# A change to a kernel

A Trainium2 kernel in Tile. Each change is traced through the code before it is run; then its result is given, and at the end why.

## The inputs

From the reference program:

~~~python
D_MODEL = 1024
BATCH = 1
SEQ = 2048
DEPTH = 1
DEC_BATCH = 8
DEC_SEQ = 1
PAST_LEN = 16384
PAGE_SIZE = 128
HEAD_DIM = 64
N_HEADS = D_MODEL // HEAD_DIM
D_RWKV = N_HEADS * HEAD_DIM
D_CONV = D_MODEL // 2
CONV_W = 31
LORA_DECAY = 64
LORA_ICLR = 64
RMS_EPS = 1e-6
GN_EPS = 64e-5
LN_EPS = 1e-5
N_SHIFT = 4 * D_RWKV + LORA_DECAY + LORA_ICLR
N_IN = N_SHIFT + 2 * D_CONV + D_CONV + 2 * D_MODEL
kernel_name = "rwkv7_conformer_gated_parallel_step"
_first_inputs = setup_inputs
_narrow_inputs = setup_inputs
~~~

The reference program's inputs, by name, type and shape:

~~~text
x_prompt: float32 [1, 2048, 1024]
x_sample: float32 [8, 1, 1024]
state_shift: float32 [1, 8, 1024]
state_wkv: float32 [1, 8, 16, 64, 64]
state_conv: float32 [1, 8, 30, 512]
norm_pre_g: float32 [1, 1024]
w_in: float32 [1, 1024, 7808]
mu_shift: float32 [1, 4224]
decay_w0: float32 [1, 1024]
decay_w2: float32 [1, 64, 1024]
iclr_a0: float32 [1, 1024]
iclr_a2: float32 [1, 64, 1024]
k_k: float32 [1, 1024]
k_a: float32 [1, 1024]
r_k: float32 [1, 16, 64]
gn_g: float32 [1, 1024]
gn_b: float32 [1, 1024]
conv_glu_b: float32 [1, 1024]
conv_w: float32 [1, 31, 512]
conv_b: float32 [1, 512]
ln_c_g: float32 [1, 512]
ln_c_b: float32 [1, 512]
w_branch_r: float32 [1, 1024, 1024]
w_branch_c: float32 [1, 512, 1024]
w_out: float32 [1, 1024, 1024]
norm_post_g: float32 [1, 1024]
~~~

## The kernel

This version passes the check below. Parts that the changes do not touch are left out, as marked.

~~~python
from contextlib import ExitStack, contextmanager, nullcontext
import concourse.bass as bass
import concourse.tile as tile
from concourse import mybir
from concourse._compat import with_exitstack
from concourse.masks import make_identity
F32 = mybir.dt.float32
F32R = mybir.dt.float32r
AF = mybir.ActivationFunctionType
ALU = mybir.AluOpType
AX = mybir.AxisListType
MARK = lambda s: None
LD, LT = 1000, 0
RJ = 3
HPW, HPS, HPG, HPU, HPZ = 1000, 1000, 1000, 1000, 1000
LN_EXP_SET = 6
DECAY = 0.6065306597126334
@with_exitstack
def rwkv7_conformer_step(
    ctx: ExitStack,
    tc: tile.TileContext,
    x_prompt, x_sample, state_shift, state_wkv, state_conv, norm_pre_g, norm_post_g,
    w_in, w_lora, x_cols, w_branch_r, w_branch_c, w_out, vecs, conv_w,
    y_prompt, y_sample, nshift_p, nwkv_p, nconv_p, nshift_s, nwkv_s, nconv_s,
):
    nc = tc.nc
    T, D = x_prompt.shape[1:]
    BS = 512
    NB = T // BS
    NS = x_sample.shape[0]
    DC = D // 2
    KT = D // 128
    HP = D // 128
    CT = DC // 128
    NTAP = 31
    C = 64
    ES = (slice(0, 64), slice(64, 128))
    NC = BS // C
    N_SHIFT = 4 * D + 128
    HB = BS // 2
    PW = HB + NS
    WX = 2 * PW
    SB = 1
    assert NB > 1
    RMS_EPS, GN_EPS, LN_EPS = 1e-6, 64e-5, 1e-5
    nc.scalar.add_instruction(
        mybir.InstLoadActFuncSet(
            name=nc.get_next_instruction_name(), engine=mybir.EngineType.Activation,
            ins=[], outs=[], act_func_set_id=LN_EXP_SET,
        )
    )
    const = ctx.enter_context(tc.tile_pool(name="const", bufs=1))
    sb = ctx.enter_context(tc.tile_pool(name="sb", bufs=1))
    PS = bass.MemoryType.PSUM
    pg = ctx.enter_context(tc.tile_pool(name="pg", bufs=2, space=PS))
    pxa = ctx.enter_context(tc.tile_pool(name="pxa", bufs=1, space=PS))
    pxb = ctx.enter_context(tc.tile_pool(name="pxb", bufs=1, space=PS))
    pc = ctx.enter_context(tc.tile_pool(name="pc", bufs=1, space=PS))
    py = ctx.enter_context(tc.tile_pool(name="py", bufs=1, space=PS))
    BUFS = dict(x=2, w=5, wraw=3, ar=2, sc=4, bkt=4, raw=6, tmp=4, gt=1, keep=4, orr=8, et=4, u=1,
                xv=2, us=2, sd=2)
    dram = ctx.enter_context(tc.tile_pool(name="dram", bufs=1, space=bass.MemoryType.DRAM))
    def pa():
        return pxa.tile([128, 512], F32, name="pa")
    def pb():
        return pxb.tile([128, 512], F32, name="pb")
    def pyt():
        return py.tile([128, 512], F32, name="py")
    def new(shape, tag, dt=F32):
        return sb.tile(shape, dt, name=tag, tag=tag, bufs=BUFS.get(tag, 1))
    def act(out, in_, func, scale=1.0, bias=0.0, accum_out=None):
        kw = {} if accum_out is None else dict(accum_out=accum_out)
        return nc.scalar.activation(out=out, in_=in_, func=func, scale=scale, bias=bias, **kw)
    def cp(out, in_):
        return act(out, in_, AF.Copy)
    def tt(out, a, b, op):
        return nc.vector.tensor_tensor(out=out, in0=a, in1=b, op=op)
    def mul(out, a, b):
        return tt(out, a, b, ALU.mult)
    def stt(out, a, s, b, op0, op1):
        return nc.vector.scalar_tensor_tensor(out=out, in0=a, scalar=s, in1=b, op0=op0, op1=op1)
    def vcp(out, in_):
        return nc.vector.tensor_copy(out=out, in_=in_)
    def mm(out, lhsT, rhs, start=True, stop=True):
        return nc.tensor.matmul(out=out, lhsT=lhsT, rhs=rhs, start=start, stop=stop)
    def f32(ap):
        return ap.bitcast(F32)
    def sigmoid(t, in_, nscale=-1.0, nbias=0.0):
        act(t, in_, AF.Exp, scale=nscale, bias=nbias)
        act(t, t, AF.Ln, bias=1.0)
        act(t, t, AF.Exp, scale=-1.0)
    def rsqrt(t, in_, eps, scale=1.0):
        act(t, in_, AF.Ln, scale=scale, bias=eps)
        act(t, t, AF.Exp, scale=-0.5)
    def split(dst_hi, dst_lo, src):
        cp(dst_hi, src)
        tt(dst_lo, src, f32(dst_hi), ALU.subtract)
    def load_split(w, src):
        with tc.high_priority(HPW):
            raw = new(w.shape[0:1] + w.shape[2:], "wraw")
            nc.sync.dma_start(out=raw, in_=src)
            split(w[:, 0], w[:, 1], raw)
    ident = const.tile([128, 128], F32, name="ident")
    make_identity(nc, ident)
    def cmem(shape, v, name):
        t = const.tile(shape, F32, name=name)
        nc.gpsimd.memset(t, v)
        return t
    eps_rms = cmem([128, 1], RMS_EPS, "eps_rms")
    eps_gn = cmem([128, 1], GN_EPS, "eps_gn")
    eps_ln = cmem([128, 1], LN_EPS, "eps_ln")
    eps_kk = cmem([128, 1], 1e-12, "eps_kk")
    ones_b = cmem([128, 128], 0.0, "ones_b")
    avg_c = cmem([128, 128], 1.0 / DC, "avg_c")
    cent = const.tile([128, 128], F32, name="cent")
    for e in range(2):
        s = slice(e * 64, e * 64 + 64)
        nc.gpsimd.memset(ones_b[s, s], 1.0)
    stt(cent, ones_b, -1.0 / 64, ident, ALU.mult, ALU.add)
    maskw = cmem([128, 128], 1.0, "maskw")
    for e in range(2):
# ... lines 122 to 125 left out
    scanm = const.tile([128, NC, C], mybir.dt.bfloat16, name="scanm")
    nc.gpsimd.memset(scanm, 1.0)
    nc.gpsimd.memset(scanm[:, :, 0:1], 0.0)
    eye_z = const.tile([128, 8, 32], F32, name="eye_z")
# ... lines 130 to 136 left out
    grp = const.tile([128, 4], F32, name="grp")
    nc.vector.tensor_reduce(out=grp, in_=ident.rearrange("p (c d) -> p d c", d=4),
                            axis=AX.X, op=ALU.add)
    for d in range(4):
        src = eye_s.rearrange("p (i d) t -> p d i t", d=4)[:, d]
        if d == 0:
            nc.vector.tensor_scalar(out=eye_z, in0=src, scalar1=grp[:, 0:1], scalar2=None, op0=ALU.mult)
        else:
            stt(eye_z, src, grp[:, d:d + 1], eye_z, ALU.mult, ALU.add)
    par_p = const.tile([128, 2], F32, name="par_p")
    nc.vector.tensor_reduce(out=par_p, in_=ident.rearrange("p (c d) -> p d c", d=2),
                            axis=AX.X, op=ALU.add)
    par_c = const.tile([128, 2], F32, name="par_c")
    nc.vector.tensor_reduce(out=par_c, in_=ident.rearrange("p (d c) -> p d c", d=2),
                            axis=AX.X, op=ALU.add)
    sel_p = const.tile([128, 64], F32, name="sel_p")
    nc.vector.tensor_reduce(out=sel_p, in_=ident.rearrange("p (c d) -> p c d", d=2),
                            axis=AX.X, op=ALU.add)
    id2 = const.tile([128, 64], F32, name="id2")
    tt(id2, ident[:, 0:64], ident[:, 64:128], ALU.add)
    place, nrow = {}, 0
    for name, _, n in _VECS:
        place[name] = (nrow, n)
        nrow += n
    rows = new([128, 128], "sc")
    nc.sync.dma_start(out=rows[0:nrow, :], in_=vecs)
    crow = new([128, 128], "sc")
# ... lines 164 to 168 left out
    prm = const.tile([128, nrow], F32, name="prm")
    vcp(prm, ps[:, 0:nrow])
    cw = const.tile([128, NTAP * CT], F32, name="cw")
    vcp(cw, ps[:, 128:128 + NTAP * CT])
    def pv(name, i=None):
        r, n = place[name]
        return prm[:, r:r + n] if i is None else prm[:, r + i:r + i + 1]
    def derived(name, src, m, a):
        t = const.tile([128, src.shape[1]], F32, name=name)
        nc.vector.tensor_scalar(out=t, in0=src, scalar1=m, scalar2=a, op0=ALU.mult, op1=ALU.add)
        return t
# ... lines 180 to 186 left out
    zbuf = [const.tile([128, NC, C], F32, name=f"zbuf{i}") for i in range(2)]
# ... lines 188 to 190 left out
    state = const.tile([128, HP, C], F32, name="state")
    nc.gpsimd.memset(state, 0.0)
    ep = const.tile([128, NC, C + 1], F32, name="ep")
    nc.gpsimd.memset(ep[:, :, 0:1], 1.0)
    hist = const.tile([128, CT, NTAP - 1], F32, name="hist")
    nc.gpsimd.memset(hist, 0.0)
    carry = const.tile([128, 33], F32, name="carry")
    sraw = const.tile([128, 2, 33, NS], F32, name="sraw")
    sconv = const.tile([128, 3 * CT, NS], F32, name="sconv")
    gate_s = const.tile([128, 2 * KT, NS], F32, name="gate_s")
    mg_s = const.tile([128, 2, KT, NS], F32R, name="mg_s")
    o_s = const.tile([128, HP, NS], F32, name="o_s")
    oc_s = const.tile([128, CT, NS], F32, name="oc_s")
    class View:
        pass
    def wload(src):
        tiles = []
        for h in range(src.shape[0]):
            w = new([128, 2, 4, 128], "w", F32R)
            load_split(w, src[h])
            tiles.append(w)
        return tiles
    FT, MTP, GTP, GM = 6, 6, 6, (3, 6)
# ... lines 214 to 216 left out
    UT = 2
    DW = (2, 1, 2, 1, 2, 1, 1, 0)
    PASSES = ((0, 0), (0, 1), (1, 0))
    def gemm(specs):
        views = []
        tl, j = None, 0
        for src, rhs, w2 in specs:
            ws = wload(src)
            v = View()
            if w2:
                tl = pg.tile([128, 2, 512], F32, name="pg")
                outs = [(tl[:, 0, 0:PW], slice(0, PW)), (tl[:, 1, 0:w2], slice(PW, PW + w2))]
                v.p, v.s = tl[:, :, 0:HB], tl[:, :, HB:PW]
            else:
                if j % 2 == 0:
                    tl = pg.tile([128, 2, 512], F32, name="pg")
                v.p, v.both = tl[:, j % 2, :], tl
                outs = [(v.p, slice(0, BS))]
                j += 1
            n = 4 * len(ws)
            for o, sl in outs:
                for kt in range(n):
                    for pi, (wp, ap) in enumerate(PASSES):
                        mm(o, ws[kt // 4][:, wp, kt % 4, :], rhs(kt, ap)[:, sl],
                           start=(kt == 0 and pi == 0), stop=(kt == n - 1 and pi == 2))
            views.append(v)
        return views
    def width(b):
        return WX if b == SB else BS
    def two(cond, t):
        return t.rearrange("p (i t) -> p i t", i=2) if cond else t
    def wide(cond, t):
        return t.rearrange("p (i t) -> p i t", i=2)[:, :, 0:HB] if cond else t
    def shift(b, v, q, dst):
        with tc.high_priority(HPS):
            shift_(b, v, q, dst)
    def shift_(b, v, q, dst):
# ... lines 254 to 265 left out
        if b < NB - 1:
            vcp(carry[:, q:q + 1], last)
    def stat(pool, mat, src):
        ps = pool()
        mm(ps[:, 0:src.shape[1]], mat, src)
        return ps[:, 0:src.shape[1]]
    def rms(src, n, junk_tag, shape):
        junk = new(shape, junk_tag)
        ss = const.tile([128, 1], F32, name="ss", bufs=4)
        act(junk[0:n], src[0:n], AF.Square, accum_out=ss[0:n])
        rstd = const.tile([128, 1], F32, name="rstd", bufs=4)
        rsqrt(rstd[0:n], ss[0:n], eps_rms[0:n], scale=1.0 / D)
        return rstd
    rms_d = [dram.tile([4, 128], F32, name=f"rms{b}") for b in range(NB)]
    def stage_rms(b):
        MARK(f"A{b}")
        rs = const.tile([128, 4], F32, name="rs4", bufs=2)
        for t in range(4):
            xt = new([128, D], "orr")
            r0 = b * BS + t * 128
            nc.sync.dma_start(out=xt, in_=x_prompt[0, r0:r0 + 128, :])
            ss = const.tile([128, 1], F32, name="ss", bufs=4)
            act(xt, xt, AF.Square, accum_out=ss)
            rsqrt(rs[:, t:t + 1], ss, eps_rms, scale=1.0 / D)
        rb = new([128, BS], "rb")
        if b == 0:
            dg = new([128, 4, 128], "tmp")
            ps = pyt()
            for t in range(4):
                nc.vector.tensor_scalar(out=dg[:, t], in0=ident, scalar1=rs[:, t:t + 1], scalar2=None, op0=ALU.mult)
                mm(ps[:, t * 128:t * 128 + 128], avg_c, dg[:, t])
            act(rb, ps, AF.Copy, scale=float(DC))
        else:
            nc.sync.dma_start(out=rms_d[b].rearrange("t p -> p t"), in_=rs)
            nc.sync.dma_start(out=rb, in_=rms_d[b].rearrange("t p -> (t p)").unsqueeze(0).to_broadcast([128, BS]))
        return rb
    def stage_a(b, rb):
        MARK(f"A{b}")
        wd = b == 0
        ht = new([128, 2, KT, WX if wd else BS], "ht", F32R)
        for k2 in range(KT // 2):
            xt = new([128, 2, BS], "x" if b else "orr")
            for i in range(2):
                kt = 2 * k2 + i
                nc.sync.dma_start(out=xt[:, i], in_=x_cols[kt, :, b * BS:b * BS + BS])
                stt(xt[:, i], xt[:, i], pv("npre", kt), rb, ALU.mult, ALU.mult)
                split(wide(wd, ht[:, 0, kt]), wide(wd, ht[:, 1, kt]), two(wd, xt[:, i]))
        if wd:
            gb = new([128, D], "orr")
            nc.sync.dma_start(out=gb[0:NS + 1], in_=norm_pre_g[0:1, :].to_broadcast([NS + 1, D]))
            xs = new([128, D], "orr")
            nc.sync.dma_start(out=xs[0:NS], in_=x_sample[:, 0, :])
            nc.sync.dma_start(out=xs[NS:NS + 1], in_=x_prompt[0, T - 1:T, :])
            sh = new([128, D], "orr")
            nc.sync.dma_start(out=sh[0:NS], in_=state_shift[0])
            rstd = rms(xs, NS + 1, "orr", [128, D])
            h9 = new([128, D], "orr")
            n1 = NS + 1
            stt(h9[0:n1], xs[0:n1], rstd[0:n1], gb[0:n1], ALU.mult, ALU.mult)
            nc.scalar.dma_start(out=nshift_s[0], in_=h9[0:NS])
            nc.scalar.dma_start(out=nshift_p[0], in_=h9[NS:NS + 1])
            ps = pa()
            psv = ps[:, 0:KT * 2 * NS].rearrange("p (k i s) -> p k i s", k=KT, i=2)
            for kt in range(KT):
                for i, src in enumerate((h9, sh)):
                    nc.tensor.transpose(out=psv[:, kt, i, :], in_=src[0:NS, kt * 128:kt * 128 + 128],
                                        identity=ident[0:NS, 0:NS])
            hv = ht.rearrange("p h k (i t) -> p h k i t", i=2)[:, :, :, :, HB:PW]
            split(hv[:, 0], hv[:, 1], psv)
        return ht
    def win(c0):
        return w_in[c0 // 128]
    def hspec(b, ht, c0):
        return (win(c0), lambda kt, part: ht[:, part, kt, :], PW if b == 0 else None)
    def tanh_rows(x):
        a = x[0:64]
        act(a, a, AF.Exp, scale=2.0)
        act(a, a, AF.Ln, bias=1.0)
        act(a, a, AF.Exp, scale=-1.0)
        nc.vector.tensor_scalar(out=a, in0=a, scalar1=-2.0, scalar2=1.0, op0=ALU.mult, op1=ALU.add)
    def stage_lora(b, ht):
        MARK(f"L{b}")
        (v,) = gemm([hspec(b, ht, 4 * D)])
        xl = new([128, BS], "tmp")
        shift(b, v, 32, xl)
        tanh_rows(xl)
        tw = new([128, 2, BS], "tw", F32R)
        for i, es in enumerate(ES):
            split(tw[es, i], tw[ES[1 - i], i], xl[es])
        return tw
    @contextmanager
    def later(n):
        p = tc.cur_priority
        tc.cur_priority = p + n
        yield
        tc.cur_priority -= n
    count = [0]
    chains = []
    def SDOP(out, in_, d):
        act(out, in_, AF.Copy, scale=d)
    UCP = vcp
    VCP = (cp, cp)
    def behind(ins):
        return nullcontext() if ins is None else tc.issue_after(ins)
    def unit_in(b, j, ht):
        c0 = j * 128
        MARK(f"g{b}.{j}")
        vr, vk = gemm([hspec(b, ht, c0), hspec(b, ht, D + c0)])
        R = new([128, BS], "raw")
        K = new([128, BS], "raw")
        shift(b, vr, j, R)
        shift(b, vk, 8 + j, K)
        vv, vz = gemm([hspec(b, ht, 2 * D + c0), hspec(b, ht, 3 * D + c0)])
        V = new([128, BS], "raw")
        Zr = new([128, BS], "raw")
        shift(b, vv, 16 + j, V)
        shift(b, vz, 24 + j, Zr)
        return R, K, V, Zr
    def unit(b, j, tw, ins):
        u = count[0]
        count[0] += 1
        c0 = j * 128
        R, K, V, Zr = ins
        MARK(f"pre{b}.{j}")
        w2 = new([128, 3, 128], "w2", F32R)
        w2r = new([128, 2, 128], "wraw")
        nc.sync.dma_start(out=w2r, in_=w_lora[j])
        cp(w2[:, 0:2], w2r)
        for i, es in enumerate(ES):
            tt(w2[es, 2], w2r[es, i], f32(w2[es, i]), ALU.subtract)
        def lora(i):
            ps = pa()
            mm(ps, w2[:, i], tw[:, i], stop=False)
            mm(ps, w2[ES[i], 2], tw[ES[i], i], start=False)
            return ps
        sw = new([128, BS], "tmp")
        sigmoid(sw, lora(0), nbias=nw0[:, j:j + 1])
        ic = new([128, BS], "tmp")
        sigmoid(ic, lora(1), nbias=na0[:, j:j + 1])
        nc.vector.tensor_tensor_scan(out=sw, data0=scanm.rearrange("p c t -> p (c t)"), data1=sw,
                                     initial=0.0, op0=ALU.mult, op1=ALU.add)
        em = new([128, BS], "tmp")
        act(em, sw, AF.Exp, scale=DECAY)
        c3 = lambda t: t.rearrange("p (c t) -> p c t", c=NC)
        act(ep[:, :, 1:C + 1], c3(sw), AF.Exp, scale=-DECAY)
        dk = const.tile([128, NC], F32, name="dk", bufs=2)
        vcp(dk, ep[:, :, C])
        kkn = new([128, BS], "tmp")
        act(kkn, K, AF.Square, scale=pv("kk", j))
        rsqrt(kkn, stat(pa, ones_b, kkn), eps_kk)
        stt(kkn, K, pv("kk", j), kkn, ALU.mult, ALU.mult)
        ar = new([128, NC, 2, C], "ar")
        stt(ar[:, :, 0, :], c3(kkn), -1.0, ep[:, :, 0:C], ALU.mult, ALU.mult)
        mul(kkn, kkn, ic)
        bk = new([128, NC, 3, C], "bk")
        mul(bk[:, :, 0, :], c3(kkn), c3(em))
        cp(bk[64:128, :, 2, :], bk[64:128, :, 0, :])
        act(ic, ic, AF.Identity, scale=pv("ka", j), bias=omka[:, j:j + 1])
        mul(K, K, ic)
        mul(bk[:, :, 1, :], c3(K), c3(em))
        mul(ar[:, :, 1, :], c3(R), ep[:, :, 1:C + 1])
        stt(R, R, pv("rk", j), K, ALU.mult, ALU.mult)
        bonv = new([128, BS], "keep")
        mul(bonv, stat(pa, ones_b, R), V)
        sz = new([128, BS], "keep")
        sigmoid(sz, Zr)
        mul(sz, sz, Zr)
        pull(UT)
        MARK(f"sc{b}.{j}")
        ps = pb()
        with behind(chains[-2] if len(chains) > 1 else None):
            for c2 in range(NC // 2):
                nc.tensor.transpose(out=ps[:, c2 * 128:c2 * 128 + 128], in_=V[:, c2 * 128:c2 * 128 + 128],
                                    identity=ident)
        xv = new([128, NC, 2, C], "xv")
        xvp = xv.rearrange("p (c i) e v -> p c i e v", i=2)
        psv = ps.rearrange("p (c e v) -> p c e v", e=2, v=C)
        for e in range(2):
            for i in range(2):
                VCP[e == i](xvp[ES[1 - e], :, i, e, :], psv[ES[i], :, e, :])
        W = [new([128, 4, 2, 128], "sc") for _ in range(2)]
        for hf in range(2):
            for e, es in enumerate(ES):
                ps = pa()
                for i in range(4):
                    c = hf * 4 + i
                    mm(ps[:, i * 128:i * 128 + 128], bk[es, c, e:e + 2].rearrange("p a t -> p (a t)"),
                       ar[es, c].rearrange("p a t -> p (a t)"))
                cp(W[hf][:, :, e, :], ps.rearrange("p (c t) -> p c t", t=128))
            for es in ES:
                blk = W[hf][es].rearrange("p c e (q t) -> p (c e) q t", q=2)
                nc.gpsimd.affine_select(out=blk, in_=blk, pattern=[[0, 8], [1, 2], [1, 64]],
                                        compare_op=ALU.is_ge, fill=0.0, base=-1, channel_multiplier=-1)
        bkt = [new([128, NC, C], "bkt") for _ in range(2)]
        for hf in range(2):
            cs = slice(hf * 4, hf * 4 + 4)
            ps = pa()
            for i in range(4):
                nc.tensor.transpose(out=ps[:, i * 128:i * 128 + 128],
                                    in_=bk[:, hf * 4 + i, 0:2].rearrange("p a t -> p (a t)"), identity=ident)
            psv = ps.rearrange("p (c e n) -> p c e n", e=2, n=C)
            cp(bkt[0][:, cs], psv[:, :, 0, :])
            for e, es in enumerate(ES):
                cp(bkt[1][es, cs], psv[ES[1 - e], :, 1, :])
        pull(UT)
        MARK(f"inv{b}.{j}")
        pr = new([128, 8, 2, 32], "gd")
        gd = pr.rearrange("p a b c -> p (a b c)")[:, 0:256].rearrange("p (c j) -> p c j", j=32)
        for hf in range(2):
            for q in range(4):
                qs, h = slice(q * 32, q * 32 + 32), q % 2
                cp(gd[qs, hf * 4:hf * 4 + 4, :], W[hf][qs, :, q // 2, h * 32:h * 32 + 32])
        gp = new([128, 32, 32], "gp")
        gpf = gp.rearrange("p a b -> p (a b)")
        nc.vector.transpose(out=gp, in_=gd.rearrange("p c j -> p j c").unsqueeze(3).to_broadcast([128, 32, NC, 4]))
        nc.vector.memset(gpf[:, 0:1024:33], 1.0)
        zr = new([128, 8, 32], "zr")
# ... lines 483 to 486 left out
        for t in range(0, 32, 2):
            n, w = t // 4 + 1, t + 2
            if t:
                mul(pr[:, 0:n, :, 0:w], zr[:, 0:n, 0:w].unsqueeze(2).to_broadcast([128, n, 2, w]),
                    gp[:, t:t + 2, 0:w].unsqueeze(1).to_broadcast([128, n, 2, w]))
                nc.vector.tensor_reduce(out=zr[:, 0:n, t:t + 2], in_=pr[:, 0:n, :, 0:w], axis=AX.X, op=ALU.add)
            stt(zr[:, 0:n, t + 1:t + 2], zr[:, 0:n, t:t + 1], sub[:, t // 2:t // 2 + 1], zr[:, 0:n, t + 1:t + 2],
                ALU.mult, ALU.add)
        zt = gd
        nc.vector.transpose(out=zt.rearrange("p c (i d) -> p i c d", d=4), in_=zr)
# ... lines 497 to 501 left out
        hi = [slice(e * 64 + 32, e * 64 + 64) for e in range(2)]
        ps = pb()
        for c in range(NC):
            for e in range(2):
                mm(ps[hi[e], c * 32:c * 32 + 32], W[c // 4][lo[e], c % 4, e, 32:64], zt[lo[e], c, :])
        pt = gpf[:, 0:NC * 32]
        for e in range(2):
            cp(pt[hi[e]], ps[hi[e], 0:NC * 32])
        ps = pb()
        for c in range(NC):
            for e in range(2):
                mm(ps[lo[e], c * 32:c * 32 + 32], pt[hi[e], c * 32:c * 32 + 32], zv[hi[e], c, 32:64])
        for e in range(2):
            cp(zv[lo[e], :, 32:64], ps[lo[e], 0:NC * 32].rearrange("p (c t) -> p c t", t=32))
        for hf in range(2):
            for e, es in enumerate(ES):
                cp(W[hf][es, :, e, 0:64], ar[es, hf * 4:hf * 4 + 4, 0, :])
        pull(UT)
        MARK(f"ch{b}.{j}")
        def head(c, e):
            return xv[ES[e], c, e, :]
        for e, es in enumerate(ES):
            cp(head(0, e), state[es, j, :])
        yps = pyt()
        for c in range(NC):
            Wc = W[c // 4][:, c % 4]
            pu = pc.tile([128, C], F32, name="pc")
            for e, es in enumerate(ES):
                mm(pu[es], Wc[:, e, 0:64], xv[:, c, e, :])
            us = new([128, C], "us")
            cp(us, pu)
            sd = new([128, C], "sd")
            for e, es in enumerate(ES):
                SDOP(sd[es], head(c, e), dk[es, c:c + 1])
            for e, es in enumerate(ES):
                mm(yps[es, c * C:c * C + C], head(c, e), ar[es, c, 1, :], stop=False)
            pu = pc.tile([128, C], F32, name="pc")
            for e, es in enumerate(ES):
                mm(pu[es], zv[es, c, :], us[es])
            cp(head(c, 0), pu[ES[0]])
            UCP(head(c, 1), pu[ES[1]])
            pu = pc.tile([128, C], F32, name="pc")
            for e, es in enumerate(ES):
                last = mm(pu[es], bkt[e][:, c, :], xv[:, c, e, :])
            for e, es in enumerate(ES):
                mm(yps[es, c * C:c * C + C], xv[:, c, e, :], Wc[:, e, 64:128], start=False)
            if c == NC - 1:
                stt(state[:, j, :], pu, dk[:, c:c + 1], sd, ALU.mult, ALU.add)
            else:
                for e, es in enumerate(ES):
                    stt(head(c + 1, e), pu[es], dk[es, c:c + 1], sd[es], ALU.mult, ALU.add)
        chains.append(last.ins)
        MARK(f"gn{b}.{j}")
        ys = new([128, BS], "gt")
        cp(ys, yps)
        pcen = stat(pyt, cent, ys)
        act(ys, pcen, AF.Square)
        rsqrt(ys, stat(pb, ones_b, ys), eps_gn, scale=1.0 / 64)
        mul(ys, pcen, ys)
        stt(ys, ys, pv("gng", j), bonv, ALU.mult, ALU.add)
        stt(ys, ys, pv("gnb", j), sz, ALU.add, ALU.mult)
        wd = b == SB
        o = new([128, 2, width(b)], "orr", F32R)
        split(wide(wd, o[:, 0]), wide(wd, o[:, 1]), two(wd, ys))
        return o
    taps = []
    def pull(n):
        with later(LT):
            while n and taps:
                if next(taps[0], None) is None:
                    taps.pop(0)
                else:
                    n -= 1
    def conv_taps(ub, acc, ct):
        nc.vector.tensor_scalar(out=acc, in0=ub[:, 0:BS], scalar1=cw[:, ct:ct + 1], scalar2=pv("convb", ct),
                                op0=ALU.mult, op1=ALU.add)
        yield True
        for tap in range(1, NTAP):
            k = tap * CT + ct
            stt(acc, ub[:, tap:tap + BS], cw[:, k:k + 1], acc, ALU.mult, ALU.add)
            yield True
    def glu(b, ht, ct):
        MARK(f"E{b}")
        while taps:
            pull(1)
        va, vb = gemm([hspec(b, ht, N_SHIFT + ct * 128), hspec(b, ht, N_SHIFT + DC + ct * 128)])
        with tc.high_priority(HPU):
            sg = new([128, BS], "tmp")
            sigmoid(two(b == 0, sg), vb.p, nbias=nglu[:, CT + ct:CT + ct + 1])
            ub = new([128, NTAP - 1 + BS], "u")
            vcp(ub[:, 0:NTAP - 1], hist[:, ct, :])
            stt(two(b == 0, ub[:, NTAP - 1:]), va.p, pv("glub", ct), two(b == 0, sg), ALU.add, ALU.mult)
        if b == 0:
            vcp(sconv[:, ct, :], va.s[:, 0, :])
            vcp(sconv[:, CT + ct, :], vb.s[:, 0, :])
        vcp(hist[:, ct, :], ub[:, BS:BS + NTAP - 1])
        acc = new([128, BS], "et")
        taps.append(conv_taps(ub, acc, ct))
        return acc
    def conv_norm(b, cs):
        MARK(f"E{b}")
        ps = pa()
        for ct in range(CT):
            mm(ps, avg_c, cs[ct], start=(ct == 0), stop=(ct == CT - 1))
        for ct in range(CT):
            tt(cs[ct], cs[ct], ps, ALU.subtract)
        ps = pa()
        for ct in range(CT):
            sq = new([128, BS], "tmp")
            act(sq, cs[ct], AF.Square)
            mm(ps, avg_c, sq, start=(ct == 0), stop=(ct == CT - 1))
        rs = new([128, BS], "tmp")
        rsqrt(rs, ps, eps_ln)
        for ct in range(CT):
            mul(cs[ct], cs[ct], rs)
            s1 = new([128, BS], "tmp")
            sigmoid(s1, cs[ct], nscale=nlng[:, ct:ct + 1], nbias=nlnb[:, ct:ct + 1])
            act(cs[ct], cs[ct], AF.Identity, scale=pv("lng", ct), bias=pv("lnb", ct))
            mul(cs[ct], cs[ct], s1)
    def conv_gate(b, ht, cs, c0):
        MARK(f"E{b}")
        for i, z in enumerate(gemm([hspec(b, ht, N_SHIFT + 2 * DC + (c0 + i) * 128) for i in range(2)])):
            ct = c0 + i
            s2 = new([128, BS], "tmp")
            with tc.high_priority(HPZ):
                sigmoid(two(b == 0, s2), z.p)
                mul(two(b == 0, s2), two(b == 0, s2), z.p)
            if b == 0:
                vcp(sconv[:, 2 * CT + ct, :], z.s[:, 0, :])
            mul(cs[ct], cs[ct], s2)
    def conv_split(b, cs):
        MARK(f"E{b}")
        wd = b == SB
        oc = []
        for ct in range(CT):
            hi = new([128, width(b)], "bkt", F32R)
            lo = new([128, width(b)], "keep", F32R)
            split(wide(wd, hi), wide(wd, lo), two(wd, cs[ct]))
            if wd:
                split(hi[:, HB:PW], lo[:, HB:PW], oc_s[:, ct, :])
            oc.append((hi, lo))
        return oc
    def bc(ap):
        return ap.unsqueeze(2).to_broadcast([128, ap.shape[1], NS])
    def decode():
        MARK("dec")
        d = sraw[:, 1]
        cur = sraw[:, 0]
# ... lines 650 to 654 left out
        def row(i):
            return arena[:, i, :]
        def slot(i):
            return row(i).rearrange("p (h s) -> p h s", h=HP)
        xl = row(0)[:, 0:NS]
        vcp(xl, d[:, 32, :])
        tanh_rows(xl)
        w2 = new([128, D], "orr")
        for i, es in enumerate(ES):
            nc.sync.dma_start(out=w2[es].rearrange("p (j c) -> p j c", c=128),
# ... lines 665 to 675 left out
        act(dec, dec, AF.Exp, scale=-DECAY)
# ... lines 677 to 690 left out
        bonv = slot(7)
# ... lines 692 to 700 left out
        dv, av, bv, kv, vv, rv = (row(i) for i in range(6))
# ... lines 702 to 704 left out
        NV = 16
# ... lines 706 to 714 left out
            def kb_(x):
                return x.unsqueeze(1).to_broadcast(half)
            def vb_(x):
                return x.unsqueeze(2).to_broadcast(half)
# ... lines 719 to 739 left out
        pcen = stat(pyt, cent, row(2))
# ... lines 741 to 750 left out
    def decode_conv():
        NH = NTAP - 1
# ... lines 753 to 767 left out
        t = const.tile([128, CT, NS], F32, name="dct")
        ua = const.tile([128, CT, NS], F32, name="dcu")
# ... lines 770 to 782 left out
        c = const.tile([128, CT, NS], F32, name="dcc")
# ... lines 784 to 787 left out
        tt(c, c, bc(pv("convb")), ALU.add)
        ps = pb()
        for ct in range(CT):
            mm(ps[:, 0:NS], avg_c, c[:, ct, :], start=(ct == 0), stop=(ct == CT - 1))
        tt(c, c, ps[:, 0:NS].unsqueeze(1).to_broadcast([128, CT, NS]), ALU.subtract)
        act(t, c, AF.Square)
        ps = pb()
        for ct in range(CT):
            mm(ps[:, 0:NS], avg_c, t[:, ct, :], start=(ct == 0), stop=(ct == CT - 1))
        rs = const.tile([128, NS], F32, name="dcr")
        rsqrt(rs, ps[:, 0:NS], eps_ln)
        mul(c, c, rs.unsqueeze(1).to_broadcast([128, CT, NS]))
        mul(c, c, bc(pv("lng")))
        tt(c, c, bc(pv("lnb")), ALU.add)
        sigmoid(t, c)
        mul(c, c, t)
        sigmoid(t, zs)
        mul(t, t, zs)
        mul(oc_s, c, t)
    G0 = N_SHIFT + 3 * DC
    gates = [[dram.tile([128, BS], F32, name=f"gate{b}_{i}") for i in range(2 * KT)] for b in range(NB)]
    def gate(b, ht, i0):
        MARK(f"P{b}")
        vs = gemm([hspec(b, ht, G0 + (i0 + i) * 128) for i in range(2)])
        s = new([128, 2, BS], "x")
        with tc.high_priority(HPG):
            if b == 0:
                for i, v in enumerate(vs):
                    act(two(True, s[:, i]), v.p, AF.Exp, scale=-1.0)
                    vcp(gate_s[:, i0 + i, :], v.s[:, 0, :])
            else:
                act(s, vs[0].both, AF.Exp, scale=-1.0)
        act(s, s, AF.Ln, bias=1.0)
        act(s, s, AF.Exp, scale=-1.0)
        for i in range(2):
            nc.sync.dma_start(out=gates[b][i0 + i], in_=s[:, i])
    def merge_prep(b, orr):
        MARK(f"F{b}")
        if b == SB:
            for j in range(HP):
                split(orr[j][:, 0, HB:PW], orr[j][:, 1, HB:PW], o_s[:, j, :])
    MTAG = ("ar", "sc", "sc", "sc", "sc", "gp", "ar", "bk")
    def merge(b, m, orr, oc):
        MARK(f"F{b}")
        wd = b == SB
        w2 = HB if wd else None
        br, bcv = gemm([(w_branch_r[m], lambda kt, part: orr[kt][:, part, :], w2),
                        (w_branch_c[m], lambda kt, part: oc[kt][part], w2)])
        sc = new([128, 2, BS], "x")
        s, c = sc[:, 0], sc[:, 1]
        nc.sync.dma_start(out=s, in_=gates[b][m])
        nc.sync.dma_start(out=c, in_=gates[b][KT + m])
        mul(two(wd, s), two(wd, s), br.p)
        mul(two(wd, c), two(wd, c), bcv.p)
        tt(s, s, c, ALU.add)
        t = new([128, 2, BS], MTAG[m], F32R)
        hi, lo = t[:, 0], t[:, 1]
        split(hi, lo, s)
        if wd:
            gr, gc = gate_s[:, m], gate_s[:, KT + m]
            mul(gr, gr, br.s[:, 0])
            mul(gc, gc, bcv.s[:, 0])
            tt(gr, gr, gc, ALU.add)
            split(mg_s[:, 0, m], mg_s[:, 1, m], gr)
        return hi, lo
    def stage_out(b, mg):
        MARK(f"G{b}")
        gb = new([128, D], "orr")
        nc.sync.dma_start(out=gb, in_=norm_post_g[0:1, :].to_broadcast([128, D]))
        toks = []
        for t in range(4):
            toks.append((t * 128, 128, x_prompt[0, b * BS + t * 128:b * BS + t * 128 + 128, :],
                         y_prompt[0, b * BS + t * 128:b * BS + t * 128 + 128, :]))
        if b == SB:
            toks.append((None, NS, x_sample[:, 0, :], y_sample[:, 0, :]))
        osb = [new([128, D], "orr") for _ in toks]
        sq = [const.tile([128, 2], F32, name="sq", bufs=10) for _ in toks]
        xrs = []
        for i, (o, n, xin, yout) in enumerate(toks):
            xr = new([128, D], "orr" if i < 2 else "x")
            nc.sync.dma_start(out=xr[0:n], in_=xin)
            xrs.append(xr)
        def finish(i):
            o, n, xin, yout = toks[i]
            ss = const.tile([128, 1], F32, name="ss", bufs=4)
            tt(ss[0:n], sq[i][0:n, 0:1], sq[i][0:n, 1:2], ALU.add)
            rstd = const.tile([128, 1], F32, name="rstd", bufs=4)
            rsqrt(rstd[0:n], ss[0:n], eps_rms[0:n], scale=1.0 / D)
            if b == NB - 1:
                for h in range(2):
                    hs = slice(h * 512, h * 512 + 512)
                    stt(osb[i][0:n, hs], pts[i][0:n] if h else osb[i][0:n, hs], rstd[0:n], gb[0:n, hs],
                        ALU.mult, ALU.mult)
                    tt(osb[i][0:n, hs], osb[i][0:n, hs], xrs[i][0:n, hs], ALU.add)
            else:
                stt(osb[i][0:n], osb[i][0:n], rstd[0:n], gb[0:n], ALU.mult, ALU.mult)
                tt(osb[i][0:n], osb[i][0:n], xrs[i][0:n], ALU.add)
            nc.scalar.dma_start(out=yout, in_=osb[i][0:n])
        for h in range(2):
            pts = []
            for i in range(2):
                t = pg.tile([128, 2, 512], F32, name="pg")
                pts += [t[:, 0, :], t[:, 1, :]]
            if b == SB:
                pts.append(pyt())
            def wout(wt, kt):
                load_split(wt, w_out[0, kt * 128:kt * 128 + 128, h * 512:h * 512 + 512])
                return wt
            def part(i, kt, wt):
                o, n, _, _ = toks[i]
                for pi, (wp, ap) in enumerate(PASSES):
                    mm(pts[i][0:n], mg_s[:, ap, kt] if o is None else mg[kt][ap][:, o:o + n], wt[:, wp, :],
                       start=(kt == 0 and pi == 0), stop=(kt == KT - 1 and pi == 2))
            def sums(i):
                n = toks[i][1]
                half = osb[i][0:n, h * 512:h * 512 + 512]
                act(half, pts[i][0:n], AF.Square, accum_out=sq[i][0:n, h:h + 1])
                if not (b == NB - 1 and h == 1):
                    cp(half, pts[i][0:n])
            if b == NB - 1 and h == 1:
                wl = new([128, 2, KT, 512], "ht", F32R)
                wts = [wout(wl[:, :, kt, :], kt) for kt in range(KT)]
                for i in range(len(toks)):
                    for kt in range(KT):
                        part(i, kt, wts[kt])
                    sums(i)
                    finish(i)
            else:
                for kt in range(KT):
                    wt = wout(new([128, 2, 512], "w", F32R), kt)
# ... lines 918 to 920 left out
                for i in range(len(toks)):
                    sums(i)
        if b < NB - 1:
            for i in range(len(toks)):
                finish(i)
    def sample_work():
        decode_conv()
        yield
        yield from decode()
    def fill(b, ht, cs, what):
        if what == "u":
            cs.append(glu(b, ht, len(cs)))
        elif what == "n":
            while taps:
                pull(1)
            conv_norm(b, cs)
        elif what in "zZ":
            conv_gate(b, ht, cs, 2 * (what == "Z"))
        else:
            gate(b, ht, 2 * int(what))
    def final_states():
        sf = new([64, HP, 2, 64], "x")
        for e, es in enumerate(ES):
            ps = pb()
            for h in range(HP):
                mm(ps[0:64, h * 64:h * 64 + 64], state[es, h, :], ident[es, es])
            cp(sf[:, :, e, :], ps[0:64].rearrange("p (h n) -> p h n", n=64))
        nc.sync.dma_start(out=nwkv_p[0, 0].rearrange("h v k -> v h k"), in_=sf.rearrange("p h e n -> p (h e) n"))
        ps = pb()
        for ct in range(CT):
            nc.tensor.transpose(out=ps[0:NTAP - 1, ct * 128:ct * 128 + 128], in_=hist[:, ct, :], identity=ident)
        cf = new([32, DC], "tmp")
        cp(cf[0:NTAP - 1], ps[0:NTAP - 1])
        nc.sync.dma_start(out=nconv_p[0, 0], in_=cf[0:NTAP - 1])
    ht = stage_a(0, stage_rms(0))
    tw = stage_lora(0, ht)
    cs = []
    ins = unit_in(0, 0, ht)
    for b in range(NB):
        last = b == NB - 1
        orr = []
        if b == SB:
            work = sample_work()
            act(gate_s, gate_s, AF.Exp, scale=-1.0)
            act(gate_s, gate_s, AF.Ln, bias=1.0)
            act(gate_s, gate_s, AF.Exp, scale=-1.0)
        for j in range(HP):
            if j == RJ and not last:
                rb = stage_rms(b + 1)
            orr.append(unit(b, j, tw, ins))
            pull(FT)
            if j < HP - 1:
                ins = unit_in(b, j + 1, ht)
            for what in (FILL0 if b == 0 else FILL2 if last else FILL1)[j]:
                fill(b, ht, cs, what)
                pull(FT)
            if b == SB:
                for _ in range(DW[j]):
                    with later(LD):
                        next(work, None)
        if b == SB:
            for _ in work:
                pass
        oc = conv_split(b, cs)
        merge_prep(b, orr)
        cs = []
        if not last:
            ht = stage_a(b + 1, rb)
            tw = stage_lora(b + 1, ht)
            cs.append(glu(b + 1, ht, 0))
            ins = unit_in(b + 1, 0, ht)
        if last:
            final_states()
        mg = []
        for m in range(KT):
            mg.append(merge(b, m, orr, oc))
            pull(MTP)
            if not last and m in GM:
                cs.append(glu(b + 1, ht, len(cs)))
        stage_out(b, mg)
        if not last:
            cs.append(glu(b + 1, ht, 3))
_VECS = [("mu", "mu_shift", 33), ("w0", "decay_w0", 8), ("a0", "iclr_a0", 8), ("kk", "k_k", 8), ("ka", "k_a", 8),
         ("rk", "r_k", 8), ("gng", "gn_g", 8), ("gnb", "gn_b", 8), ("glub", "conv_glu_b", 8), ("convb", "conv_b", 4),
         ("lng", "ln_c_g", 4), ("lnb", "ln_c_b", 4), ("npre", "norm_pre_g", 8)]
def _tiles(w):
    k, n = w.shape
    return w.reshape(k // 512, 4, 128, n // 128, 128).transpose(3, 0, 2, 1, 4)
def _layout(a):
    import numpy as np
    a = {k: np.asarray(v) for k, v in a.items()}
    out = {k: a[k] for k in ("x_prompt", "x_sample", "state_shift", "state_wkv", "state_conv", "norm_pre_g",
                             "norm_post_g")}
    out["w_in"] = _tiles(a["w_in"][0])
    lora = np.concatenate([a["decay_w2"][0], a["iclr_a2"][0]])
# ... lines 1016 to 1024 left out
def _out_shapes(a):
    x, xs = a["x_prompt"].shape, a["x_sample"].shape
    w, cv = a["state_wkv"].shape, a["state_conv"].shape
    return [x, xs, (w[0], x[0], x[2]), (w[0], x[0]) + tuple(w[2:]), (cv[0], x[0]) + tuple(cv[2:]),
            (w[0], xs[0], xs[2]), w, cv]
def kernel(**inputs):
# ... lines 1031 to 1036 left out
    for name, a in _layout(inputs).items():
        arrays[f"in_{name}_dram"] = a
        args.append(nc.dram_tensor(f"in_{name}_dram", a.shape, _mybir.dt.from_np(a.dtype), kind="ExternalInput").ap())
    shapes = _out_shapes(inputs)
    for i, shape in enumerate(shapes):
        args.append(nc.dram_tensor(f"out_{i}_dram", list(shape), _mybir.dt.float32, kind="ExternalOutput").ap())
    with _tile.TileContext(nc) as tc:
        rwkv7_conformer_step(tc, *args)
    r = _run(nc, [arrays], core_ids=[0])
    return tuple(r.results[0][f"out_{i}_dram"] for i in range(len(shapes)))
~~~

## The check

Each version is built for the chip and then run in the instruction-level simulator with its race detector on. The run must end, and the outputs must be finite and agree with the reference within bounds. A version can fail by a data race, a semaphore race, a deadlock, NaN or inf, wrong values, a read of memory that it has not written, or a refusal by the build. The simulator fills memory that was never written with NaN and refuses most reads of bytes that still belong to an earlier tile. Tile gives a tile its slot at its first write; tiles of one tag take their slots in the order in which the code first writes them, while other ready work may be reordered; a deadlock over slots is found when the kernel is built. The race detector takes semaphore waits and drains, with what follows from them, as order. Queue order serves between TensorE's matmuls and transposes, except in the row-tile case below; on another engine it does not order a compute instruction's write after an earlier compute instruction's read, whatever the distance. It also counts as data races, when nothing orders them, two engines on one PSUM bank and 32-partition quadrant, reads included; two matmuls from different row tiles of one tiling mode into one bank and quadrant; and two Pool instructions in which different Q7 cores both read or both write the same 16 partitions, the cores being counted from each operand's start partition. A wait on an engine's compute instruction covers its earlier compute instructions. Most reads of SBUF or PSUM bytes last written under another tensor's name are refused, padding included.

## Change 1, to the kernel above

~~~diff
--- before.py
+++ after.py
@@ -12,6 +12,7 @@
 MARK = lambda s: None
 LD, LT = 1000, 0
 RJ = 3
+HPT = 0
 HPW, HPS, HPG, HPU, HPZ = 1000, 1000, 1000, 1000, 1000
 LN_EXP_SET = 6
 DECAY = 0.6065306597126334
@@ -57,7 +58,7 @@
     pxb = ctx.enter_context(tc.tile_pool(name="pxb", bufs=1, space=PS))
     pc = ctx.enter_context(tc.tile_pool(name="pc", bufs=1, space=PS))
     py = ctx.enter_context(tc.tile_pool(name="py", bufs=1, space=PS))
-    BUFS = dict(x=2, w=5, wraw=3, ar=2, sc=4, bkt=4, raw=6, tmp=4, gt=1, keep=4, orr=8, et=4, u=1,
+    BUFS = dict(x=2, w=5, wraw=3, ar=2, sc=4, bkt=4, raw=6, zr0=1, tmp=4, gt=1, keep=3, orr=8, et=4, u=1,
                 xv=2, us=2, sd=2)
     dram = ctx.enter_context(tc.tile_pool(name="dram", bufs=1, space=bass.MemoryType.DRAM))
     def pa():
@@ -372,20 +373,23 @@
         MARK(f"g{b}.{j}")
         vr, vk = gemm([hspec(b, ht, c0), hspec(b, ht, D + c0)])
         R = new([128, BS], "raw")
+        shift(b, vr, j, R)
         K = new([128, BS], "raw")
-        shift(b, vr, j, R)
         shift(b, vk, 8 + j, K)
-        vv, vz = gemm([hspec(b, ht, 2 * D + c0), hspec(b, ht, 3 * D + c0)])
+        z = [hspec(b, ht, 3 * D + c0 - 128)] if j else []
+        vs = gemm([hspec(b, ht, 2 * D + c0)] + z)
         V = new([128, BS], "raw")
-        Zr = new([128, BS], "raw")
-        shift(b, vv, 16 + j, V)
-        shift(b, vz, 24 + j, Zr)
-        return R, K, V, Zr
+        shift(b, vs[0], 16 + j, V)
+        return (R, K, V), z_in(b, j - 1, vs[1]) if j else None
+    def z_in(b, j, v):
+        Zr = new([128, BS], "zr0")
+        shift(b, v, 24 + j, Zr)
+        return Zr
     def unit(b, j, tw, ins):
         u = count[0]
         count[0] += 1
         c0 = j * 128
-        R, K, V, Zr = ins
+        R, K, V = ins
         MARK(f"pre{b}.{j}")
         w2 = new([128, 3, 128], "w2", F32R)
         w2r = new([128, 2, 128], "wraw")
@@ -427,9 +431,6 @@
         stt(R, R, pv("rk", j), K, ALU.mult, ALU.mult)
         bonv = new([128, BS], "keep")
         mul(bonv, stat(pa, ones_b, R), V)
-        sz = new([128, BS], "keep")
-        sigmoid(sz, Zr)
-        mul(sz, sz, Zr)
         pull(UT)
         MARK(f"sc{b}.{j}")
         ps = pb()
@@ -551,19 +552,24 @@
                 for e, es in enumerate(ES):
                     stt(head(c + 1, e), pu[es], dk[es, c:c + 1], sd[es], ALU.mult, ALU.add)
         chains.append(last.ins)
-        MARK(f"gn{b}.{j}")
-        ys = new([128, BS], "gt")
-        cp(ys, yps)
-        pcen = stat(pyt, cent, ys)
-        act(ys, pcen, AF.Square)
-        rsqrt(ys, stat(pb, ones_b, ys), eps_gn, scale=1.0 / 64)
-        mul(ys, pcen, ys)
-        stt(ys, ys, pv("gng", j), bonv, ALU.mult, ALU.add)
-        stt(ys, ys, pv("gnb", j), sz, ALU.add, ALU.mult)
-        wd = b == SB
-        o = new([128, 2, width(b)], "orr", F32R)
-        split(wide(wd, o[:, 0]), wide(wd, o[:, 1]), two(wd, ys))
-        return o
+        def tail(Zr):
+            MARK(f"gn{b}.{j}")
+            ys = new([128, BS], "gt")
+            cp(ys, yps)
+            pcen = stat(pyt, cent, ys)
+            act(ys, pcen, AF.Square)
+            rsqrt(ys, stat(pb, ones_b, ys), eps_gn, scale=1.0 / 64)
+            mul(ys, pcen, ys)
+            sz = new([128, BS], "tmp")
+            sigmoid(sz, Zr)
+            mul(sz, sz, Zr)
+            stt(ys, ys, pv("gng", j), bonv, ALU.mult, ALU.add)
+            stt(ys, ys, pv("gnb", j), sz, ALU.add, ALU.mult)
+            wd = b == SB
+            o = new([128, 2, width(b)], "orr", F32R)
+            split(wide(wd, o[:, 0]), wide(wd, o[:, 1]), two(wd, ys))
+            return o
+        return tail
     taps = []
     def pull(n):
         with later(LT):
@@ -885,9 +891,12 @@
             nc.scalar.dma_start(out=yout, in_=osb[i][0:n])
         for h in range(2):
             pts = []
-            for i in range(2):
-                t = pg.tile([128, 2, 512], F32, name="pg")
-                pts += [t[:, 0, :], t[:, 1, :]]
+            if b == NB - 1 and h == 1:
+                pts = [pa(), pb(), pyt(), pg.tile([128, 2, 512], F32, name="pg")[:, 0, :]]
+            else:
+                for i in range(2):
+                    t = pg.tile([128, 2, 512], F32, name="pg")
+                    pts += [t[:, 0, :], t[:, 1, :]]
             if b == SB:
                 pts.append(pyt())
             def wout(wt, kt):
@@ -955,7 +964,7 @@
     ht = stage_a(0, stage_rms(0))
     tw = stage_lora(0, ht)
     cs = []
-    ins = unit_in(0, 0, ht)
+    ins, _ = unit_in(0, 0, ht)
     for b in range(NB):
         last = b == NB - 1
         orr = []
@@ -967,10 +976,16 @@
         for j in range(HP):
             if j == RJ and not last:
                 rb = stage_rms(b + 1)
-            orr.append(unit(b, j, tw, ins))
+            tail = unit(b, j, tw, ins)
             pull(FT)
             if j < HP - 1:
-                ins = unit_in(b, j + 1, ht)
+                ins, Zr = unit_in(b, j + 1, ht)
+            else:
+                MARK(f"g{b}.{j}")
+                (v,) = gemm([hspec(b, ht, 3 * D + j * 128)])
+                Zr = z_in(b, j, v)
+            with tc.high_priority(HPT):
+                orr.append(tail(Zr))
             for what in (FILL0 if b == 0 else FILL2 if last else FILL1)[j]:
                 fill(b, ht, cs, what)
                 pull(FT)
@@ -988,7 +1003,7 @@
             ht = stage_a(b + 1, rb)
             tw = stage_lora(b + 1, ht)
             cs.append(glu(b + 1, ht, 0))
-            ins = unit_in(b + 1, 0, ht)
+            ins, _ = unit_in(b + 1, 0, ht)
         if last:
             final_states()
         mg = []
~~~

### Trace

1. Diff, hunk by hunk.
 - `HPT = 0`: a new constant, passed to `tc.high_priority`.
 - `BUFS`: new tag `zr0=1`; `keep` goes from 4 to 3.
 - `unit_in`: R is shifted before K is created; the gemm for z moves one unit later; `z_in` writes `Zr` under tag `zr0`; the function returns a pair.
 - `unit`: unpacks three tiles; the `sz` block under `keep` goes.
 - `tail(Zr)`: the former group-norm block as a closure; `sz` is now under `tmp`.
 - `stage_out`: `pts` for the last block's second half come from `pa`, `pb`, `pyt` and one `pg`.
 - Main loop: two-value unpacking, a separate z gemm at j = 7, the `tail` call, and the unpacking in the b + 1 prologue.

2. `HPT`. It is used as `tc.high_priority(HPT)` around `tail(Zr)`. It touches priority only, never a buffer or a dependency, since Tile derives those from accesses.

3. `BUFS`, the space. `zr0` is [128, 512] fp32, 2048 bytes per partition, and `keep` loses one slot. The `keep` users printed are `bonv` [128, BS] and `lo` in `conv_split`, `new([128, width(b)], "keep", F32R)`. With `HB = 256`, `NS = 8`, `PW = 264`, `WX = 528`, the widest slot is 2112 bytes. Growth is therefore zero or slightly negative. The space does not fail from this.

4. `BUFS`, the count of `keep`. Who holds such tiles at the same time?
 - In `unit`, only `bonv` remains: written in `unit`, last read in its `tail` by `stt(ys, ys, pv("gng", j), bonv, ...)`. One is live at a time, at most two in overlap. Three slots serve that.
 - In `conv_split`, `for ct in range(CT)` with `CT = DC // 128 = 512 // 128 = 4` makes one `lo` per trip: ct 0, 1, 2, 3. Each pair goes into `oc`, and `oc` is returned to `merge`. Four `lo` tiles therefore want to be live together, against three slots.

5. Can the first `lo` be released before the fourth is written? By hand, for b = 0:
 - ct = 0, 1, 2: `split(wide(wd, hi), wide(wd, lo), two(wd, cs[ct]))` writes lo0, lo1, lo2, which take the three slots once earlier `bonv` tiles are released. `hi` uses `bkt`, four slots, enough.
 - ct = 3: the first write of lo3, the `tt(dst_lo, ...)` in `split`, needs a fourth slot. Tile gives a slot at the first write, and tiles of one tag are first written in code order, so lo3 waits until one of lo0 to lo2 is released, after all that tile's readers.
 - Readers: `merge` calls `gemm` with `(w_branch_c[m], lambda kt, part: oc[kt][part], w2)`. `PASSES = ((0, 0), (0, 1), (1, 0))` contains `ap = 1`, so `oc[kt][1]` is read. A D/2 = 512-row matrix makes one weight tile of four kt by `_tiles`' reshape `k // 512, 4`, so kt runs 0..3.
 - Trip m = 0: the matmuls read lo0, lo1, lo2, then lo3 at kt = 3. Trip m = 4 and trip m = 7 (`KT = 8`) do the same. lo0's last reader is in m = 7.

 So lo3's write waits for m = 7's read of lo0, lo1 or lo2. Can m = 7's matmuls run ahead of m = 0's?

6. Priority might reorder ready work, so the chain is followed through PSUM. Each `gemm` of `merge` outside SB takes one `pg` tile for both specs, from `bufs=2`. The tile of m = 0 is released only after `mul(two(wd, s), two(wd, s), br.p)` and `mul(two(wd, c), two(wd, c), bcv.p)`, and the second needs the finished accumulation group, including its kt = 3 passes on lo3. With two slots, m = 0 and m = 1 hold both, each needing lo3, and m = 2 cannot first-write its `pg` tile. m = 7 is thus never reached, no `lo` is released, and lo3 is never written. The cycle is closed: lo3 write → release of lo0 → m = 7 → `pg` slots → m = 0 evacuation → lo3. No schedule escapes it. In b = 1 the same holds, with each spec taking its own `pg` tile.

7. Does a smaller live set exist that would spare the fourth slot? `lo` has no other copy, and `oc` is read by all eight merges after `conv_split` has finished. The removed `sz` block freed one `keep` slot in `unit` only; the four that `conv_split` needs were not touched by it. The suspicion stands.

8. Remaining places, briefly: `unit_in`. `return (R, K, V), z_in(...) if j else None` parses as a pair whose second member is conditional, matching `ins, Zr = ...` and `ins, _ = ...`. `raw` with six slots holds three tiles of unit j and three of j + 1. The z columns for unit j - 1 are `3 * D + c0 - 128`, the right tile, and the shift index `24 + (j - 1)` agrees.

9. `zr0` and `tail`. One `Zr` is written by `z_in` in unit_in(j + 1) and read by `sigmoid(sz, Zr)` and `mul(sz, sz, Zr)` in the tail that follows; the next is written one unit later, so one slot suffices. `yps` from `py` stays live until `cp(ys, yps)`; in between, printed code uses `pg` in gemm and Vector work in `pull`, no `pyt()`. `stage_rms` uses `pyt()` only for b == 0, before the loop. `shift_` is partly left out and is not judged here. At j = 7 `z_in(b, j, v)` supplies `Zr`, so the last unit is covered.

10. `stage_out`. For b = 3 and h = 1 there are four tokens, since SB = 1, and four PSUM tiles in four different pools, each [128, 512] fp32, one bank, as the Trainium skill's PSUM page asks of a matmul output. `final_states` uses `pb` earlier and copies it out. This closes.

11. Weighing: one fault, certain on every schedule and met first in block 0's merge. Four simultaneously live `lo` tiles share three `keep` slots, and the merge that would release one needs the fourth. The forecast is a deadlock over slots, found when the kernel is built.

Verdict before the run: it deadlocks (chance of passing: 3 in 100).

### Result

The version deadlocked.

~~~text
DeadlockException: Deadlock detected!
Tile x_8303 (needed by I-8304, InstDMACopy from kernel.py::844) is waiting for a slot of tag 'x' (without tag= or offset=, a tile's tag is its name) of pool 'sb' (bufs=2); all of that tag's slots are held by x_8169, x_8236.
Tile zr_10196 (needed by I-10197, InstTensorCopy from kernel.py::84) is waiting for a slot of tag 'zr' (without tag= or offset=, a tile's tag is its name) of pool 'sb' (bufs=1); all of that tag's slots are held by zr_9399.
Tile pg_8261 (needed by I-8262, InstMatmult from kernel.py::86) is waiting for a slot of tag 'pg' (without tag= or offset=, a tile's tag is its name) of pool 'pg' (bufs=2); all of that tag's slots are held by pg_8127, pg_8194.
Tile u_8757 (needed by I-8758, InstTensorCopy from kernel.py::84) is waiting for a slot of tag 'u' (without tag= or offset=, a tile's tag is its name) of pool 'sb' (bufs=1); all of that tag's slots are held by u_8465.
Tile orr_8829 (needed by I-8830, InstDMACopy from kernel.py::862) is waiting for a slot of tag 'orr' (without tag= or offset=, a tile's tag is its name) of pool 'sb' (bufs=8); all of that tag's slots are held by orr_1291, orr_2245, orr_3206, orr_4195, orr_5156, orr_6017, orr_6818, orr_7424.
Tile keep_7831 (needed by I-7833, InstTensorTensor from kernel.py::78) is waiting for a slot of tag 'keep' (without tag= or offset=, a tile's tag is its name) of pool 'sb' (bufs=3); all of that tag's slots are held by keep_7819, keep_7823, keep_7827.
Tile w_8318 (needed by I-8321, InstActivation from kernel.py::74) is waiting for a slot of tag 'w' (without tag= or offset=, a tile's tag is its name) of pool 'sb' (bufs=5); all of that tag's slots are held by w_8152, w_8219, w_8251, w_8256, w_8286.
Tile wraw_8393 (needed by I-8394, InstDMACopy from kernel.py::102) is waiting for a slot of tag 'wraw' (without tag= or offset=, a tile's tag is its name) of pool 'sb' (bufs=3); all of that tag's slots are held by wraw_8319, wraw_8324, wraw_8354.
[cut]
~~~

## Trying a fix

Steps 4 to 6 found this. `keep_7831`, first written by the subtraction in `split`, is the fourth `lo`; `keep_7819`, `keep_7823` and `keep_7827` are the first three, filling `bufs=3`. `pg_8127` and `pg_8194` close the ring. The fourth needs a slot elsewhere: `zr0` is idle then.

~~~diff
--- before.py
+++ after.py
@@ -642,5 +642,5 @@
         for ct in range(CT):
             hi = new([128, width(b)], "bkt", F32R)
-            lo = new([128, width(b)], "keep", F32R)
+            lo = new([128, width(b)], "keep" if ct < CT - 1 else "zr0", F32R)
             split(wide(wd, hi), wide(wd, lo), two(wd, cs[ct]))
             if wd:
~~~

Three `lo` tiles fit `keep`; the fourth takes `zr0`, whose last `Zr` is read in the tail before `conv_split`, and whose next `Zr` comes after all eight merges. The `zr0` slot grows to 2112 bytes, so `keep` and `zr0` together take 4 × 2112, the total of the passing version's `keep`. The risk is a second fault behind the first, in left-out lines or the new `stage_out` tiles. Chance of passing: 90 in 100.

The patched version passed the check.

The run confirms that `zr0` can carry the fourth `lo`; the patched version was not run on a chip. The patch cures the fault and keeps the change whole. It adds an order: the next `Zr` waits for the last merge's reads of the fourth `lo`.

## Why change 1 failed

The rule that decides is Tile's: a slot comes at a tile's first write and goes back after its last accessor. A list filled in a loop and read whole by each later merge therefore needs a slot for each of its tiles before the first merge can finish. The same `conv_split` lines stand in the original kernel, protected there by `keep=4`.

On a chip. The build stops while the instructions are being ordered, so no program exists and nothing reaches a chip.

The trace in hindsight. The forecast was right. Step 5 decided it, and the message agrees, down to InstTensorTensor. Step 6's chain is confirmed: the held `pg` tiles 8127 and 8194 and the waiting 8261 are 67 apart, as are the `x` tiles 8169, 8236 and 8303, which fits one `pg` tile per merge outside SB. Steps 4, 5 and 6, on which the forecast rests, hold; step 10 is wrong in one point that decides nothing, since the `pg` tile is [128, 2, 512], two banks, and it is the slice `[:, 0, :]` taken from it that is one bank. Step 9 left `shift_` unjudged because its lines are left out. The patched version keeps `keep=3`, `zr0=1`, the `tail` closure and the `stage_out` tiles, so the check accepts them together; no run tested any of them alone.

To carry over. When a change removes one user of a shared tag and lowers its `bufs`, count the largest set of tiles that the remaining users of the tag keep live together, such as a list filled in a loop and read by every later matmul group.
